# A change to a kernel

A Trainium2 kernel in raw Bass. Each change is traced through the code before it is run; then its result is given, and at the end why.

## The inputs

From the reference program:

~~~python
D_MODEL = 1024
BATCH = 1
SEQ = 2048
DEPTH = 1
DEC_BATCH = 1
DEC_SEQ = 512
PAST_LEN = 128
N_MIXERS = 4
D_FF = 4 * D_MODEL
EPS = 1e-6
POOL_WINDOWS = (2, 4, 8, 16)
N_POOL_GROUPS = len(POOL_WINDOWS)
POOL_GROUP = D_MODEL // N_POOL_GROUPS
CONV_WIDTH = 31
SGU_WIDTH = D_MODEL
SGU_HEADS = 4
SGU_HEAD_DIM = SGU_WIDTH // SGU_HEADS
SGU_CHUNK = 128
FNET_GROUPS = 4
FNET_GROUP = D_MODEL // FNET_GROUPS
N_POOL_LAYERS = (DEPTH - 0 + N_MIXERS - 1) // N_MIXERS
N_CONV_LAYERS = (DEPTH - 1 + N_MIXERS - 1) // N_MIXERS
N_SGU_LAYERS = (DEPTH - 2 + N_MIXERS - 1) // N_MIXERS
N_FNET_LAYERS = (DEPTH - 3 + N_MIXERS - 1) // N_MIXERS
kernel_name = "interleaved_pool_conv_sgu_fourier_encoder"
_drawn_inputs = setup_inputs
def setup_inputs(seed: int = 0) -> dict:
    key = jax.random.key(seed)
    ks = jax.random.split(key, 32)
    D = D_MODEL
    def nrm(k, shape, scale):
        return jax.random.normal(k, shape, jnp.float32) * scale
    def gain(k, shape):
        return 1.0 + 0.05 * jax.random.normal(k, shape, jnp.float32)
    return {
        "x_prompt": nrm(ks[0], (BATCH, SEQ, D), 1.0),
        "x_sample": nrm(ks[1], (DEC_BATCH, DEC_SEQ, D), 1.0),
        "norm_mix_g": gain(ks[2], (DEPTH, D)),
        "norm_mlp_g": gain(ks[3], (DEPTH, D)),
        "w_up": nrm(ks[4], (DEPTH, D, D_FF), D ** -0.5),
        "w_down": nrm(ks[5], (DEPTH, D_FF, D), D_FF ** -0.5),
        "final_norm_g": gain(ks[6], (D,)),
        "pool_w": nrm(ks[7], (N_POOL_LAYERS, N_POOL_GROUPS, POOL_GROUP, POOL_GROUP), POOL_GROUP ** -0.5),
        "pool_scale": gain(ks[8], (N_POOL_LAYERS, D)),
        "conv_w_in": nrm(ks[9], (N_CONV_LAYERS, D, 2 * D), D ** -0.5),
        "conv_b_in": nrm(ks[10], (N_CONV_LAYERS, 2 * D), 0.02),
        "conv_dw": nrm(ks[11], (N_CONV_LAYERS, CONV_WIDTH, D), CONV_WIDTH ** -0.5),
        "conv_dw_b": nrm(ks[12], (N_CONV_LAYERS, D), 0.02),
        "conv_ln_g": gain(ks[13], (N_CONV_LAYERS, D)),
        "conv_ln_b": nrm(ks[14], (N_CONV_LAYERS, D), 0.02),
        "conv_w_out": nrm(ks[15], (N_CONV_LAYERS, D, D), D ** -0.5),
        "conv_b_out": nrm(ks[16], (N_CONV_LAYERS, D), 0.02),
        "sgu_w_in": nrm(ks[17], (N_SGU_LAYERS, D, 2 * SGU_WIDTH), D ** -0.5),
        "sgu_b_in": nrm(ks[18], (N_SGU_LAYERS, 2 * SGU_WIDTH), 0.02),
        "sgu_ln_g": gain(ks[19], (N_SGU_LAYERS, SGU_WIDTH)),
        "sgu_ln_b": nrm(ks[20], (N_SGU_LAYERS, SGU_WIDTH), 0.02),
        "sgu_ws": nrm(ks[21], (N_SGU_LAYERS, SGU_HEADS, SGU_CHUNK, SGU_CHUNK), SGU_CHUNK ** -0.5),
        "sgu_bs": gain(ks[22], (N_SGU_LAYERS, SGU_HEADS, SGU_CHUNK)),
        "sgu_w_out": nrm(ks[23], (N_SGU_LAYERS, SGU_WIDTH, D), SGU_WIDTH ** -0.5),
        "sgu_b_out": nrm(ks[24], (N_SGU_LAYERS, D), 0.02),
        "fnet_w_out": nrm(ks[25], (N_FNET_LAYERS, D, D), D ** -0.5),
        "fnet_b_out": nrm(ks[26], (N_FNET_LAYERS, D), 0.02),
    }
def setup_inputs(seed=0):
    import zlib
    import numpy as np
    out = dict(_drawn_inputs(seed))
    spreads = {}
    factors = {}
    for name, (base, spread) in spreads.items():
        noise = np.random.default_rng([zlib.crc32(name.encode()), seed]).standard_normal(out[name].shape)
        drawn = base * np.exp(spread * noise) if base else spread * noise
        out[name] = __import__('jax').numpy.asarray(drawn.astype(out[name].dtype))
    for name, factor in factors.items():
        out[name] = (out[name] * factor).astype(out[name].dtype)
    return out
~~~

## The kernel

This version passes the check below. Parts that the changes do not touch are left out, as marked.

~~~python
from contextlib import ExitStack
import concourse.bass as bass
from concourse import mybir
from concourse.alu_op_type import AluOpType as ALU
P = 128
D = 1024
F = 4096
GT = 512
GROUPS = 5
EPS = 1e-6
WINDOWS = 4
WC = D // WINDOWS
CT = WC // P
HALO = 8
HT = GT + 2 * HALO
NORMS = GT // P + 1
FC = 256
CHUNKS = F // FC
FT = FC // P
DT = D // P
TT = GT // P
HALF = 512
NH = D // HALF
OUTS = TT * NH
RING = 4
MIX_PAIRS = WINDOWS
PAIRS = CHUNKS // 2
PAIR_OUTS = 2 * OUTS
MIX_PAIR_OUTS = PAIR_OUTS + TT
GROUP_OUTS = PAIRS * PAIR_OUTS + WINDOWS * TT
# ... lines 31 to 44 stand in the diff
        def sb(name, shape, dt=f32):
            return ctx.enter_context(nc.sbuf_tensor(name, shape, dt))
        def pb(name, shape):
# ... lines 48 to 61 stand in the diff
        a_lo = sb("a_lo", [P, 2, FT, GT], f32r)
        wd_last_hi = h2_hi[:, 0:FT * NH, :]
        wd_last_lo = h2_lo[:, 0:FT * NH, :]
        acc = sb("acc", [P, TT, D])
        xr = sb("xr", [P, TT, D])
        xh = sb("xh", [2 * HALO, D])
        xw = sb("xw", [P, NORMS, WC])
        ht = sb("ht", [P, CT, HT])
        sums = [sb(f"sums{i}", [P, CT, HT]) for i in range(2)]
        end_scale = sb("end_scale", [P, WINDOWS, CT, 2, HALO])
        dt_hi = sb("dt_hi", [P, CT, GT], f32r)
        dt_lo = sb("dt_lo", [P, CT, GT], f32r)
        junk = dt_hi[:, :, :].rearrange("p c t -> p (c t)")
        x1 = sb("x1", [P, TT, D])
        pw_hi = sb("pw_hi", [P, WINDOWS * CT, WC], f32r)
        pw_lo = sb("pw_lo", [P, WINDOWS * CT, WC], f32r)
        g_fin_b = sb("g_fin_b", [P, D])
        g_mix_c = sb("g_mix_c", [P, DT])
        g_mlp_c = sb("g_mlp_c", [P, DT])
        ident = sb("ident", [P, P])
        power = sb("power", [P, NORMS])
        eps = sb("eps", [P, NORMS])
        ms_x = sb("ms_x", [P, NORMS])
        me_x = sb("me_x", [P, NORMS])
        rs_x = sb("rs_x", [P, NORMS])
        ms_m = sb("ms_m", [P, TT])
        me_m = sb("me_m", [P, TT])
        rs_m = sb("rs_m", [P, TT])
        ms_f = sb("ms_f", [P, TT])
        me_f = sb("me_f", [P, TT])
# ... lines 92 to 100 stand in the diff
        const_set = sem("const_set")
# ... lines 102 to 108 stand in the diff
        wd_hi_done = sem("wd_hi_done")
        wd_lo_done = sem("wd_lo_done")
        up_done = sem("up_done")
        relu_done = sem("relu_done")
        square_done = sem("square_done")
        a_hi_done = sem("a_hi_done")
        a_lo_done = sem("a_lo_done")
        ring_full = sem("ring_full")
        ring_read = sem("ring_read")
# ... lines 118 to 123 stand in the diff
        xw_done = sem("xw_done")
        x_turned = sem("x_turned")
        ht_done = sem("ht_done")
        summed = sem("summed")
        diff_done = sem("diff_done")
        dt_hi_done = sem("dt_hi_done")
        dt_lo_done = sem("dt_lo_done")
        ms_m_done = sem("ms_m_done")
        me_m_done = sem("me_m_done")
        rs_m_done = sem("rs_m_done")
        x1n_done = sem("x1n_done")
# ... lines 135 to 140 left out
        final_done = sem("final_done")
        block = ctx.enter_context(nc.Block())
        def ring_base(g):
# ... lines 144 to 179 stand in the diff
            def load_halos(m):
                sp.dma_start(xh[:, :], halos[m]).then_inc(halo_in, 16)
            def load_ends(m):
                sp.dma_start(end_scale[:, :, :, :, :], ends[m]).then_inc(ends_in, 16)
            def store(g):
                for j in range(TT):
                    sp.wait_ge(final_done, TT * g + j + 1)
                    sp.dma_start(out[g, j * P:(j + 1) * P, :], acc[:, j, :]).then_inc(acc_moved, 16)
# ... lines 188 to 217 stand in the diff
                    step(n0 + CHUNKS - 1, CHUNKS - 1, 0)
# ... lines 219 to 230 stand in the diff
            group(GROUPS - 2, True, False)
            group(GROUPS - 1, False, False)
# ... lines 233 to 259 stand in the diff
                    if j > 0:
                        act.wait_ge(ms_x_done, NORMS * m + j)
                    rows, src = (P, xr[:, j, :]) if j < TT else (2 * HALO, xh[:, :])
                    mean_square(src, ms_x[0:rows, j:j + 1], rows).then_inc(ms_x_done, 1)
            def norm_rows(m, w):
                act.wait_ge(rs_x_done, m + 1)
                for j in range(NORMS):
# ... lines 267 to 275 stand in the diff
                    act.wait_ge(x_turned, TURNS * v + c + 1)
                    nc.scalar.copy(ht[:, c, HALO:HALO + GT], mix_ps[:, c, :]).then_inc(ht_done, 1)
                act.wait_ge(x_turned, TURNS * v + TURNS)
                both = ht[:, :, :].rearrange("p c (a b) -> p c a b", b=HALO)[:, :, 0:HT // HALO:HT // HALO - 1, :]
                src = mix_ps[:, 0, 0:CT * P].rearrange("p (c a b) -> p c a b", c=CT, b=HALO)[:, :, 0:2, :]
                nc.scalar.copy(both, src).then_inc(ht_done, 1)
            def split_pooled(m, w):
                act.wait_ge(diff_done, WINDOWS * m + w + 1)
                nc.scalar.copy(dt_hi[:, :, :], sums[w % 2][:, :, HALO:HALO + GT]).then_inc(dt_hi_done, 1)
            def mixed_stats(m, outs):
                act.wait_ge(ring_read, outs)
                for j in range(TT):
                    if j > 0:
                        act.wait_ge(ms_m_done, TT * m + j)
                    mean_square(x1[:, j, :], ms_m[:, j:j + 1]).then_inc(ms_m_done, 1)
            def norm_mixed(m):
                act.wait_ge(rs_m_done, m + 1)
                for j in range(TT):
                    nc.scalar.activation(xr[:, j, :], x1[:, j, :], ACT.Copy,
                                         scale=rs_m[:, j:j + 1]).then_inc(x1n_done, 1)
            def split_h2(m, d):
                act.wait_ge(transposed, DT * m + d + 1)
                nc.scalar.activation(h2_hi[:, d, :], mix_ps[:, d % 2, :], ACT.Copy,
                                     scale=g_mlp_c[:, d:d + 1]).then_inc(h2_hi_done, 1)
            def final_stats(g, outs_before):
                for j in range(TT):
                    act.wait_ge(ring_read, outs_before + NH * (j + 1))
# ... lines 303 to 357 stand in the diff
                outs = ring_base(g)
                for w in range(MIX_PAIRS):
# ... lines 360 to 386 stand in the diff
            with act.Fori(0, PAIRS - 1) as i:
# ... lines 388 to 395 stand in the diff
                nc.scalar.copy(wd_last_hi[:, NH * t:NH * (t + 1), :],
                               wd_raw[:, t, :].rearrange("p (h e) -> p h e", h=NH)).then_inc(wd_hi_done, 1)
# ... lines 398 to 407 stand in the diff
                    dve.wait_ge(wd_hi_done, FT * n + t + 1)
                    nc.vector.tensor_tensor(wd_lo[:, t, :], wd_raw[:, t, :], wd_hi[:, t, :].bitcast(f32),
                                            ALU.subtract).then_inc(wd_lo_done, 1)
# ... lines 411 to 420 left out
            def add_pooled(m, w, outs):
                for j in range(TT):
                    c = ds(w * WC, WC)
                    dve.wait_ge(ring_full, outs + j + 1)
# ... lines 425 to 431 stand in the diff
            def split_pooled(m, w):
                dve.wait_ge(dt_hi_done, WINDOWS * m + w + 1)
                nc.vector.tensor_tensor(dt_lo[:, :, :], sums[w % 2][:, :, HALO:HALO + GT],
                                        dt_hi[:, :, :].bitcast(f32), ALU.subtract).then_inc(dt_lo_done, 1)
            def split_h2(m, d):
                dve.wait_ge(h2_hi_done, DT * m + d + 1)
                nc.vector.scalar_tensor_tensor(h2_lo[:, d, :], mix_ps[:, d % 2, :], g_mlp_c[:, d:d + 1],
                                               h2_hi[:, d, :].bitcast(f32),
                                               ALU.mult, ALU.subtract).then_inc(h2_lo_done, 1)
            def finish(g, j):
                dve.wait_ge(rs_f_done, TT * g + j + 1)
                nc.vector.scalar_tensor_tensor(acc[:, j, :], acc[:, j, :], rs_f[:, j:j + 1], g_fin_b[:, :],
                                               ALU.mult, ALU.mult).then_inc(final_done, 1)
# ... lines 445 to 475 stand in the diff
            split_wu(1, 1)
            def step(n, slot, outs, after={}, first_of=None):
# ... lines 478 to 489 stand in the diff
                step(n, 0, outs, first_of=first_of)
                step(n + 1, 1, outs + OUTS)
            def mix_pair(g, w):
# ... lines 493 to 498 left out
            with dve.Fori(0, GROUPS - 1) as g:
# ... lines 500 to 504 left out
                    pair(n0 + 2 * i + 1, outs + WINDOWS * TT + i * PAIR_OUTS)
                n = n0 + CHUNKS - 1
                last = outs + GROUP_OUTS - PAIR_OUTS
# ... lines 508 to 521 stand in the diff
            g = GROUPS - 1
            n0 = CHUNKS * g
            pair(n0 + 1, LAST_BASE, first_of=g)
# ... lines 525 to 547 left out
        def _(pool):
# ... lines 549 to 564 left out
                rms(ms_m[:, :], me_m[:, :], rs_m[:, :], TT, me_m_done, m + 1, rs_m_done)
            def final_rms(g):
                for j in range(TT):
# ... lines 568 to 575 stand in the diff
                n0 = CHUNKS * g
# ... lines 577 to 583 stand in the diff
                with pool.Fori(2 * MIX_PAIRS + 1, CHUNKS) as i:
                    squares(n0 + i + 1)
                final_rms(g)
            n0 = CHUNKS * (GROUPS - 1)
            with pool.Fori(1, CHUNKS) as i:
                squares(n0 + i)
            final_rms(GROUPS - 1)
# ... lines 591 to 605 stand in the diff
                    pe.wait_ge(relu_done, FT * (n - 1) + t + 1)
                    up_tile(n, t)
# ... lines 608 to 624 left out
            def down(n, slot, outs, final=False, after={}):
                down_ready(n)
                for o in range(OUTS):
                    down_out(slot, outs, o, final)
                    for work in after.get(o, []):
# ... lines 630 to 636 stand in the diff
                                                   xw[:, j, c * P:(c + 1) * P], ident[:, :])
                    last.then_inc(x_turned, 1)
            def turn_halos(m, w):
                pe.wait_ge(ht_done, TURNS * (WINDOWS * m + w) + 1)
                for c in range(CT):
# ... lines 642 to 649 stand in the diff
                        pe.wait_ge(ring_read, outs + j + 1 - RING)
# ... lines 651 to 659 stand in the diff
                    pe.wait_ge(ht_done, TURNS * WINDOWS * (m + 1))
                else:
                    pe.wait_ge(h2_lo_done, DT * m + d - 1)
                for j in range(TT):
                    last = nc.tensor.transpose(mix_ps[:, d % 2, j * P:(j + 1) * P],
# ... lines 665 to 686 stand in the diff
            with pe.Fori(0, GROUPS - 1) as g:
                n0 = CHUNKS * g
                outs = ring_base(g)
# ... lines 690 to 706 left out
                    down(n, 1, outs_i + OUTS)
                n = n0 + CHUNKS - 1
# ... lines 709 to 721 stand in the diff
            n0 = CHUNKS * (GROUPS - 1)
            with pe.Fori(0, PAIRS - 1) as i:
# ... lines 724 to 736 left out
    scale = np.ones((GROUPS, WINDOWS, 2, HALO), np.float32)
# ... lines 738 to 744 left out
    scale = np.broadcast_to(scale[:, None, :, None], (GROUPS, P, WINDOWS, CT, 2, HALO))
    return np.ascontiguousarray(scale)
def kernel(x_prompt, x_sample, norm_mix_g, norm_mlp_g, w_up, w_down, final_norm_g, pool_w, pool_scale, **unused):
# ... lines 748 to 752 left out
    for seq in seqs:
        edge = np.zeros((HALO, D), np.float32)
        rows = np.concatenate([edge, seq, edge])
        for at in range(0, len(seq), GT):
            halos.append(np.concatenate([rows[at:at + HALO], rows[at + HALO + GT:at + HT]]))
# ... lines 758 to 765 stand in the diff
        "g_mlp": np.ascontiguousarray(np.asarray(norm_mlp_g)[0].reshape(DT, P).T),
        "g_fin": np.ascontiguousarray(np.asarray(final_norm_g)),
# ... lines 768 to 778 left out
~~~

## The check

Each version is built for the chip and then run in the instruction-level simulator with its race detector on. The run must end, and the outputs must be finite and agree with the reference within bounds. A version can fail by a data race, a semaphore race, a deadlock, NaN or inf, wrong values, a read of memory that it has not written, or a refusal by the build. The simulator fills memory that was never written with NaN and refuses most reads of bytes that still belong to an earlier tile.

## Change 1, to the kernel above

~~~diff
--- before.py
+++ after.py
@@ -31,14 +31,16 @@
 ACC_LOADS = 2 * 16
 FIRST_OUTS = WINDOWS * TT
 TURNS = CT + 1
+TURN_ORDER = (3, 2, 1, 0)
+POOL_ORDER = (3, 1, 0, 2)
+ACT_ROWS = (0, 1)
+DVE_ROWS = (2, 3)
 SUM_STEPS = [sum(v + 2 for v in range(w)) for w in range(WINDOWS + 1)]
 def build(nc, x, halos, w_up, w_down, pool_w, pool_scale, g_mix, g_mlp, g_fin, ends, ident_in, out):
     f32 = mybir.dt.float32
     f32r = mybir.dt.float32r
     ACT = mybir.ActivationFunctionType
     ds = bass.ds
-    w_up_v = w_up.rearrange("(t p) f -> p t f", p=P)
-    w_down_v = w_down.rearrange("(t p) d -> p t d", p=P)
     pool_w_v = pool_w.rearrange("g (t p) e -> p (g t) e", p=P)
     ctx = ExitStack()
     with ctx:
@@ -48,14 +50,20 @@
             return ctx.enter_context(nc.psum_tensor(name, shape, f32))
         def sem(name):
             return ctx.enter_context(nc.semaphore(name))
+        with ExitStack() as rooms:
+            def room(name, shape):
+                return rooms.enter_context(nc.sbuf_tensor(name, shape, f32))
+            first_rows = room("first_rows", [P, TT, D])
+            first_ht = [room(f"first_ht{w}", [P, CT, HT]) for w in range(WINDOWS - 1)]
+            first_sums = [[room(f"first_sums{w}{i}", [P, CT, HT]) for i in range(2)] for w in (1, 2)]
         h2_hi = sb("h2_hi", [P, DT, GT], f32r)
         h2_lo = sb("h2_lo", [P, DT, GT], f32r)
-        wu_raw = sb("wu_raw", [P, DT, FC])
-        wu_hi = sb("wu_hi", [P, DT, FC], f32r)
-        wu_lo = sb("wu_lo", [P, DT, FC], f32r)
-        wd_raw = sb("wd_raw", [P, FT, D])
         wd_hi = sb("wd_hi", [P, FT, D], f32r)
         wd_lo = sb("wd_lo", [P, FT, D], f32r)
+        wu_raw = sb("wu_raw", [P, FT, DT, P])
+        wu_hi = sb("wu_hi", [P, FT, DT, P], f32r)
+        wu_lo = sb("wu_lo", [P, FT, DT, P], f32r)
+        wd_raw = sb("wd_raw", [P, FT, D])
         relu = sb("relu", [P, FT, GT])
         square = sb("square", [P, FT, GT])
         a_hi = sb("a_hi", [P, 2, FT, GT], f32r)
@@ -92,9 +100,17 @@
         rs_f = sb("rs_f", [P, TT])
         pw_raw = acc[:, 0:2, :].rearrange("p a (b e) -> p (a b) e", e=WC)
         scale_b = acc[:, 2, :]
+        first_halos = relu[0:2 * HALO, :, :].rearrange("p c t -> p (c t)")
+        first_ht = first_ht + [ht]
+        first_room = [sums, *first_sums, sums]
+        first_dt = [(dt_hi[:, :, :], dt_lo[:, :, :]), (h2_hi[:, 0:CT, :], h2_hi[:, CT:2 * CT, :])]
         up_ps = pb("up_ps", [P, FT, HALF])
         ring_ps = pb("ring_ps", [P, RING, HALF])
         mix_ps = pb("mix_ps", [P, 2, HALF])
+        first_banks = [(mix_ps[:, 0, :], mix_ps[:, 1, :]), (ring_ps[:, 0, :], ring_ps[:, 1, :]),
+                       (ring_ps[:, 2, :], ring_ps[:, 3, :]), (up_ps[:, 1, :], mix_ps[:, 0, :])]
+        first_halo_bank = up_ps[:, 0, 0:WINDOWS * CT * 2 * HALO].rearrange(
+            "p (w c t) -> p w c t", w=WINDOWS, c=CT)
         acc_moved = sem("acc_moved")
         g_mix_in = sem("g_mix_in")
         gain_in = sem("gain_in")
@@ -102,7 +118,7 @@
         pool_scaled = sem("pool_scaled")
         pool_hi = sem("pool_hi")
         pool_lo = sem("pool_lo")
-        wu_in = sem("wu_in")
+        wu_in = [sem(f"wu_in{t}") for t in range(FT)]
         wu_hi_done = sem("wu_hi_done")
         wu_lo_done = sem("wu_lo_done")
         wd_in = sem("wd_in")
@@ -118,6 +134,9 @@
         xr_in = [sem(f"xr_in{j}") for j in range(TT)]
         halo_in = sem("halo_in")
         ends_in = sem("ends_in")
+        first_normed = [sem(f"first_normed{h}") for h in range(NH)]
+        first_summed = [sem(f"first_summed{w}") for w in range(WINDOWS)]
+        first_x1n = [sem(f"first_x1n{h}") for h in range(NH)]
         ms_x_done = sem("ms_x_done")
         me_x_done = sem("me_x_done")
         rs_x_done = sem("rs_x_done")
@@ -144,36 +163,42 @@
             return FIRST_OUTS + g * GROUP_OUTS
         LAST_BASE = ring_base(GROUPS - 1)
         MIX_END = MIX_PAIRS * MIX_PAIR_OUTS
-        def window_sums(engine, eng, m, w):
-            eng.wait_ge(ends_in, 16 * (m + 1))
-            eng.wait_ge(ht_done, TURNS * (WINDOWS * m + w + 1))
-            done = SUM_STEPS[WINDOWS] * m + SUM_STEPS[w]
+        def window_sums(engine, eng, w, ht, room, done_sem, done):
             src = ht
             for level in range(w + 1):
                 shift = 2 ** level
                 last = level == w
                 first = HALO - 2 ** w
                 n = GT + 2 ** (w + 1) - 2 * shift
-                dst, to = sums[level % 2], (2 ** w if last else 0)
+                dst, to = room[level % 2], (2 ** w if last else 0)
                 engine.tensor_tensor(dst[:, :, first + to:first + to + n], src[:, :, first:first + n],
-                                     src[:, :, first + shift:first + shift + n], ALU.add).then_inc(summed, 1)
+                                     src[:, :, first + shift:first + shift + n], ALU.add).then_inc(done_sem, 1)
                 done = done + 1
-                eng.wait_ge(summed, done)
+                eng.wait_ge(done_sem, done)
                 src = dst
             ends_of = src[:, :, HALO:HALO + GT].rearrange("p c (a b) -> p c a b", b=HALO)
             both = ends_of[:, :, 0:GT // HALO:GT // HALO - 1, :]
-            engine.tensor_tensor(both, both, end_scale[:, w, :, :, :], ALU.mult).then_inc(summed, 1)
+            engine.tensor_tensor(both, both, end_scale[:, w, :, :, :], ALU.mult).then_inc(done_sem, 1)
+        def sum_first(engine, eng, w):
+            eng.wait_ge(ends_in, 16)
+            eng.wait_ge(ht_done, TURNS * (TURN_ORDER.index(w) + 1))
+            window_sums(engine, eng, w, first_ht[w], first_room[w], first_summed[w], 0)
+        def pooled(w):
+            return first_room[w][w % 2][:, :, HALO:HALO + GT]
         @block.sync
         def _(sp):
-            def load_wu(n, k):
-                sp.dma_start(wu_raw[:, :, :], w_up_v[:, :, ds(k * FC, FC)]).then_inc(wu_in, 16)
-            def load_wd(n, k):
-                sp.dma_start(wd_raw[:, :, :], w_down_v[:, ds(k * FT, FT), :]).then_inc(wd_in, 16)
+            def load_wu(k, t):
+                sp.dma_start(wu_raw[:, t, :, :], w_up[k, t]).then_inc(wu_in[t], 16)
+            def next_wu(n, k):
+                for t in range(FT):
+                    sp.wait_ge(wu_lo_done, FT * (n - 1) + t + 1)
+                    load_wu(k, t)
+            def load_wd(k):
+                sp.dma_start(wd_raw[:, :, :], w_down[k]).then_inc(wd_in, 16)
             def step(n, k, k_next):
-                sp.wait_ge(wu_lo_done, 2 * n + 2)
-                load_wu(n + 1, k_next)
-                sp.wait_ge(wd_lo_done, 2 * n)
-                load_wd(n, k)
+                next_wu(n + 1, k_next)
+                sp.wait_ge(wd_lo_done, FT * n)
+                load_wd(k)
             def load_rows(m):
                 for j in range(TT):
                     sp.dma_start(xr[:, j, :], x[m, j * P:(j + 1) * P, :]).then_inc(xr_in[j], 16)
@@ -188,30 +213,35 @@
             def prefetch_rows(m):
                 sp.wait_ge(transposed, DT * m)
                 load_rows(m)
-                sp.wait_ge(xw_done, NORMS * WINDOWS * m)
+                sp.wait_ge(xw_done, NORMS * WINDOWS * (m - 1))
                 load_halos(m)
-                sp.wait_ge(summed, SUM_STEPS[WINDOWS] * m)
+                sp.wait_ge(summed, SUM_STEPS[WINDOWS] * (m - 1))
                 load_ends(m)
             load_rows(0)
             load_halos(0)
+            sp.dma_start(g_mix_c[:, :], g_mix).then_inc(g_mix_in, 16)
+            sp.dma_start(scale_b, pool_scale.partition_broadcast(P)).then_inc(acc_moved, 16)
+            sp.dma_start(pw_raw, pool_w_v).then_inc(acc_moved, 16)
+            sp.dma_start(ident[:, :], ident_in).then_inc(gain_in, 16)
             load_ends(0)
-            sp.dma_start(pw_raw, pool_w_v).then_inc(acc_moved, 16)
-            sp.dma_start(scale_b, pool_scale.partition_broadcast(P)).then_inc(acc_moved, 16)
-            sp.dma_start(g_mix_c[:, :], g_mix).then_inc(g_mix_in, 16)
             sp.dma_start(g_mlp_c[:, :], g_mlp).then_inc(gain_in, 16)
-            sp.dma_start(ident[:, :], ident_in).then_inc(gain_in, 16)
             sp.dma_start(g_fin_b[:, :], g_fin.partition_broadcast(P)).then_inc(gain_in, 16)
-            load_wu(0, 0)
-            load_wd(0, 0)
-            sp.wait_ge(wu_lo_done, 2)
-            load_wu(1, 1)
-            prefetch_rows(1)
-            sp.wait_ge(wu_lo_done, 4)
-            load_wu(2, 2)
+            for t in range(FT):
+                load_wu(0, t)
+            load_wd(0)
+            next_wu(1, 1)
+            sp.wait_ge(transposed, DT)
+            load_rows(1)
+            sp.wait_ge(first_normed[0], NORMS)
+            load_halos(1)
+            for w in range(WINDOWS):
+                sp.wait_ge(first_summed[w], w + 2)
+            load_ends(1)
+            next_wu(2, 2)
             def group(g, mixer, prefetch):
                 n0 = CHUNKS * g
                 sp.wait_ge(wd_lo_done, 2 * (n0 + 1))
-                load_wd(n0 + 1, 1)
+                load_wd(1)
                 with sp.Fori(2, CHUNKS - 1) as k:
                     step(n0 + k, k, k + 1)
                 if mixer:
@@ -219,12 +249,11 @@
                     step(n0 + CHUNKS, 0, 1)
                 else:
                     sp.wait_ge(wd_lo_done, 2 * (n0 + CHUNKS - 1))
-                    load_wd(n0 + CHUNKS - 1, CHUNKS - 1)
+                    load_wd(CHUNKS - 1)
                 if prefetch:
                     prefetch_rows(g + 2)
                 if mixer:
-                    sp.wait_ge(wu_lo_done, 2 * (n0 + CHUNKS + 2))
-                    load_wu(n0 + CHUNKS + 2, 2)
+                    next_wu(n0 + CHUNKS + 2, 2)
                 store(g)
             with sp.Fori(0, GROUPS - 2) as g:
                 group(g, True, True)
@@ -233,27 +262,29 @@
             sp.wait_ge(acc_moved, ACC_LOADS + 16 * TT * GROUPS)
         @block.scalar
         def _(act):
-            def split_wu(n):
-                for h in range(2):
-                    act.wait_ge(wu_in, 16 * (n + 1))
-                    act.wait_ge(up_done, FT * n)
-                    s = slice(h * DT // 2, (h + 1) * DT // 2)
-                    nc.scalar.copy(wu_hi[:, s, :], wu_raw[:, s, :]).then_inc(wu_hi_done, 1)
+            def split_wu(n, t, first=False):
+                act.wait_ge(wu_in[t], 16 * (n + 1))
+                if not first:
+                    act.wait_ge(up_done, FT * (n - 1) + t + 1)
+                nc.scalar.copy(wu_hi[:, t, :, :], wu_raw[:, t, :, :]).then_inc(wu_hi_done, 1)
             def split_wd(n, outs_before):
                 for t in range(FT):
                     act.wait_ge(wd_in, 16 * (n + 1))
                     act.wait_ge(ring_full, outs_before)
                     nc.scalar.copy(wd_hi[:, t, :], wd_raw[:, t, :]).then_inc(wd_hi_done, 1)
-            def activate(n, slot, first=False):
+            def activate(n, slot, t, first=False):
+                act.wait_ge(up_done, FT * n + t + 1)
+                if not first:
+                    act.wait_ge(square_done, FT * (n - 1) + t + 1)
+                nc.scalar.activation(relu[:, t, :], up_ps[:, t, :], ACT.Relu).then_inc(relu_done, 1)
+                act.wait_ge(relu_done, FT * n + t + 1)
+                nc.scalar.activation(a_hi[:, slot, t, :], relu[:, t, :], ACT.Square).then_inc(a_hi_done, 1)
+            def follow_up(n, slot, first=False):
                 for t in range(FT):
-                    act.wait_ge(up_done, FT * n + t + 1)
-                    if not first:
-                        act.wait_ge(square_done, FT * (n - 1) + t + 1)
-                    nc.scalar.activation(relu[:, t, :], up_ps[:, t, :], ACT.Relu).then_inc(relu_done, 1)
-                    act.wait_ge(relu_done, FT * n + t + 1)
-                    nc.scalar.activation(a_hi[:, slot, t, :], relu[:, t, :], ACT.Square).then_inc(a_hi_done, 1)
-            def mean_square(src, dst, rows=P):
-                return nc.scalar.activation(junk[0:rows, :], src, ACT.Square, scale=D ** -0.5, accum_out=dst)
+                    activate(n, slot, t, first)
+                    split_wu(n + 1, t)
+            def mean_square(src, dst, rows=P, squares=junk):
+                return nc.scalar.activation(squares[0:rows, :], src, ACT.Square, scale=D ** -0.5, accum_out=dst)
             def row_stats(m):
                 for j in range(NORMS):
                     act.wait_ge(xr_in[j] if j < TT else halo_in, 16 * (m + 1))
@@ -267,9 +298,6 @@
                     rows, src = (P, xr[:, j, ds(w * WC, WC)]) if j < TT else (2 * HALO, xh[:, ds(w * WC, WC)])
                     nc.scalar.activation(xw[0:rows, j, :], src, ACT.Copy,
                                          scale=rs_x[0:rows, j:j + 1]).then_inc(xw_done, 1)
-            def next_norm_rows(m, w):
-                act.wait_ge(x_turned, TURNS * (WINDOWS * m + w))
-                norm_rows(m, w)
             def keep_turned(m, w):
                 v = WINDOWS * m + w
                 for c in range(CT):
@@ -303,55 +331,79 @@
                     if j > 0:
                         act.wait_ge(ms_f_done, TT * g + j)
                     mean_square(acc[:, j, :], ms_f[:, j:j + 1]).then_inc(ms_f_done, 1)
-            act.wait_ge(const_set, 4)
-            row_stats(0)
-            norm_rows(0, 0)
-            for w in range(WINDOWS):
-                if w > 0:
-                    act.wait_ge(diff_done, w)
-                keep_turned(0, w)
-                if w + 1 < WINDOWS:
-                    next_norm_rows(0, w + 1)
-                if w == 0:
-                    for q in range(2):
-                        act.wait_ge(pool_scaled, 4 * q + 4)
-                        nc.scalar.copy(pw_hi[:, 4 * q:4 * q + 4, :],
-                                       pw_raw[:, 4 * q:4 * q + 4, :]).then_inc(pool_hi, 1)
-                else:
-                    act.wait_ge(ring_full, TT * w)
-                split_pooled(0, w)
-            for h in range(2):
-                act.wait_ge(wu_in, 16)
-                nc.scalar.copy(wu_hi[:, h * DT // 2:(h + 1) * DT // 2, :],
-                               wu_raw[:, h * DT // 2:(h + 1) * DT // 2, :]).then_inc(wu_hi_done, 1)
-            mixed_stats(0, FIRST_OUTS)
-            norm_mixed(0)
+            act.wait_ge(const_set, 3)
+            for j in ACT_ROWS:
+                act.wait_ge(xr_in[j], 16)
+                mean_square(xr[:, j, :], ms_x[:, j:j + 1], squares=first_rows[:, j, :]).then_inc(ms_x_done, 1)
+            act.wait_ge(halo_in, 16)
+            mean_square(xh[:, :], ms_x[0:2 * HALO, TT:TT + 1], 2 * HALO).then_inc(ms_x_done, 1)
+            def first_norm(h):
+                c = slice(h * HALF, (h + 1) * HALF)
+                act.wait_ge(rs_x_done, 1)
+                for j in ACT_ROWS:
+                    nc.scalar.activation(first_rows[:, j, c], xr[:, j, c], ACT.Copy,
+                                         scale=rs_x[:, j:j + 1]).then_inc(first_normed[h], 1)
+                nc.scalar.activation(first_halos[:, c], xh[:, c], ACT.Copy,
+                                     scale=rs_x[0:2 * HALO, TT:TT + 1]).then_inc(first_normed[h], 1)
+            def first_keep(i):
+                to = first_ht[TURN_ORDER[i]]
+                for c in range(CT):
+                    act.wait_ge(x_turned, TURNS * i + c + 1)
+                    nc.scalar.copy(to[:, c, HALO:HALO + GT], first_banks[i][c]).then_inc(ht_done, 1)
+                act.wait_ge(x_turned, TURNS * i + TURNS)
+                both = to[:, :, :].rearrange("p c (a b) -> p c a b", b=HALO)[:, :, 0:HT // HALO:HT // HALO - 1, :]
+                src = first_halo_bank[:, TURN_ORDER[i], :, :].rearrange("p c (a b) -> p c a b", b=HALO)
+                nc.scalar.copy(both, src).then_inc(ht_done, 1)
+            def first_split(i):
+                act.wait_ge(diff_done, i + 1)
+                if i > 1:
+                    act.wait_ge(ring_full, TT * (i - 1))
+                nc.scalar.copy(first_dt[i % 2][0], pooled(POOL_ORDER[i])).then_inc(dt_hi_done, 1)
+            first_norm(1)
+            first_keep(0)
+            first_keep(1)
+            first_norm(0)
+            first_keep(2)
+            first_keep(3)
+            for q in range(2):
+                act.wait_ge(pool_scaled, 4 * q + 4)
+                nc.scalar.copy(pw_hi[:, 4 * q:4 * q + 4, :], pw_raw[:, 4 * q:4 * q + 4, :]).then_inc(pool_hi, 1)
+            first_split(0)
+            first_split(1)
+            for t in range(FT):
+                split_wu(0, t, first=True)
+            first_split(2)
+            first_split(3)
+            act.wait_ge(ring_read, FIRST_OUTS)
+            for j in ACT_ROWS:
+                mean_square(x1[:, j, :], ms_m[:, j:j + 1], squares=first_rows[:, j, :]).then_inc(ms_m_done, 1)
+            act.wait_ge(rs_m_done, 1)
+            for h in range(NH):
+                c = slice(h * HALF, (h + 1) * HALF)
+                for j in ACT_ROWS:
+                    nc.scalar.activation(xr[:, j, c], x1[:, j, c], ACT.Copy,
+                                         scale=rs_m[:, j:j + 1]).then_inc(first_x1n[h], 1)
             act.wait_ge(gain_in, 48)
             for d in range(DT):
                 split_h2(0, d)
-            activate(0, 0, first=True)
-            split_wu(1)
+            follow_up(0, 0, first=True)
             def pair(n, outs):
                 split_wd(n - 1, outs)
-                activate(n, 1)
-                split_wu(n + 1)
+                follow_up(n, 1)
                 split_wd(n, outs + OUTS)
-                activate(n + 1, 0)
-                split_wu(n + 2)
+                follow_up(n + 1, 0)
             def mix_pair(g, w):
                 n = CHUNKS * g + 2 * w + 1
                 outs = ring_base(g) + w * MIX_PAIR_OUTS
                 split_wd(n - 1, outs)
                 if w == 0:
                     row_stats(g + 1)
-                activate(n, 1)
-                split_wu(n + 1)
-                next_norm_rows(g + 1, w)
+                follow_up(n, 1)
+                norm_rows(g + 1, w)
                 act.wait_ge(dt_lo_done, WINDOWS * (g + 1) + w)
                 keep_turned(g + 1, w)
                 split_wd(n, outs + OUTS)
-                activate(n + 1, 0)
-                split_wu(n + 2)
+                follow_up(n + 1, 0)
                 split_pooled(g + 1, w)
             with act.Fori(0, GROUPS - 1) as g:
                 n0 = CHUNKS * g
@@ -360,27 +412,26 @@
                     mix_pair(g, w)
                 n = n0 + 2 * MIX_PAIRS + 1
                 split_wd(n - 1, outs + MIX_END)
-                activate(n, 1)
-                split_wu(n + 1)
+                follow_up(n, 1)
                 mixed_stats(g + 1, outs + MIX_END)
                 norm_mixed(g + 1)
                 split_wd(n, outs + MIX_END + OUTS)
-                activate(n + 1, 0)
-                split_wu(n + 2)
+                follow_up(n + 1, 0)
                 with act.Fori(1, PAIRS - 1 - MIX_PAIRS) as i:
                     pair(n0 + 2 * (i + MIX_PAIRS) + 1, outs + MIX_END + i * PAIR_OUTS)
                 last = outs + GROUP_OUTS - PAIR_OUTS
                 n = n0 + CHUNKS - 1
                 split_wd(n - 1, last)
-                activate(n, 1)
+                activate(n, 1, 0)
+                split_wu(n + 1, 0)
+                activate(n, 1, 1)
                 split_h2(g + 1, 0)
                 split_h2(g + 1, 1)
-                split_wu(n + 1)
+                split_wu(n + 1, 1)
                 for d in range(2, DT):
                     split_h2(g + 1, d)
                 split_wd(n, last + OUTS)
-                activate(n + 1, 0)
-                split_wu(n + 2)
+                follow_up(n + 1, 0)
                 final_stats(g, last + OUTS)
                 act.wait_ge(ms_f_done, TT * (g + 1))
             n0 = CHUNKS * (GROUPS - 1)
@@ -388,8 +439,9 @@
                 pair(n0 + 2 * i + 1, LAST_BASE + i * PAIR_OUTS)
             last = LAST_BASE + (PAIRS - 1) * PAIR_OUTS
             split_wd(n0 + CHUNKS - 2, last)
-            activate(n0 + CHUNKS - 1, 1)
             n = n0 + CHUNKS - 1
+            for t in range(FT):
+                activate(n, 1, t)
             for t in range(FT):
                 act.wait_ge(wd_in, 16 * (n + 1))
                 act.wait_ge(up_done, FT * (n + 1))
@@ -398,10 +450,9 @@
             final_stats(GROUPS - 1, last + OUTS)
         @block.vector
         def _(dve):
-            def split_wu(n, h):
-                s = slice(h * DT // 2, (h + 1) * DT // 2)
-                dve.wait_ge(wu_hi_done, 2 * n + h + 1)
-                nc.vector.tensor_tensor(wu_lo[:, s, :], wu_raw[:, s, :], wu_hi[:, s, :].bitcast(f32),
+            def split_wu(n, t):
+                dve.wait_ge(wu_hi_done, FT * n + t + 1)
+                nc.vector.tensor_tensor(wu_lo[:, t, :, :], wu_raw[:, t, :, :], wu_hi[:, t, :, :].bitcast(f32),
                                         ALU.subtract).then_inc(wu_lo_done, 1)
             def split_wd(n):
                 for t in range(FT):
@@ -425,7 +476,7 @@
                     nc.vector.tensor_tensor(x1[:, j, c], ring_ps[:, j, 0:WC], xr[:, j, c],
                                             ALU.add).then_inc(ring_read, 1)
             def subtract_own(m, w):
-                dve.wait_ge(summed, SUM_STEPS[WINDOWS] * m + SUM_STEPS[w + 1])
+                dve.wait_ge(summed, SUM_STEPS[WINDOWS] * (m - 1) + SUM_STEPS[w + 1])
                 s = sums[w % 2][:, :, HALO:HALO + GT]
                 nc.vector.scalar_tensor_tensor(s, s, 0.5 ** (w + 1), ht[:, :, HALO:HALO + GT],
                                                ALU.mult, ALU.subtract).then_inc(diff_done, 1)
@@ -445,31 +496,65 @@
             nc.vector.memset(power[:, :], -0.5).then_inc(const_set, 1)
             nc.vector.memset(eps[:, :], EPS).then_inc(const_set, 1)
             nc.vector.memset(ms_x[:, :], 1.0).then_inc(const_set, 1)
+            for j in DVE_ROWS:
+                dve.wait_ge(xr_in[j], 16)
+                if j == DVE_ROWS[0]:
+                    dve.wait_ge(const_set, 3)
+                nc.vector.scalar_tensor_tensor(first_rows[:, j, :], xr[:, j, :], 1.0 / D, xr[:, j, :],
+                                               ALU.mult, ALU.mult,
+                                               accum_out=ms_x[:, j:j + 1]).then_inc(ms_x_done, 1)
             nc.vector.memset(xw[:, TT, :], 0.0).then_inc(const_set, 1)
+            for h in (1, 0):
+                c = slice(h * HALF, (h + 1) * HALF)
+                for j in DVE_ROWS:
+                    dve.wait_ge(rs_x_done, 1)
+                    nc.vector.tensor_scalar(first_rows[:, j, c], xr[:, j, c], rs_x[:, j:j + 1], None,
+                                            ALU.mult).then_inc(first_normed[h], 1)
             dve.wait_ge(acc_moved, ACC_LOADS)
             dve.wait_ge(g_mix_in, 16)
             for q in range(WINDOWS * CT):
                 nc.vector.scalar_tensor_tensor(pw_raw[:, q, :], pw_raw[:, q, :], g_mix_c[:, q:q + 1],
                                                scale_b[:, (q // CT) * WC:(q // CT + 1) * WC],
                                                ALU.mult, ALU.mult).then_inc(pool_scaled, 1)
-            for w in range(WINDOWS):
-                if w > 0:
-                    dve.wait_ge(dt_lo_done, w)
-                window_sums(nc.vector, dve, 0, w)
-                subtract_own(0, w)
-                if w == 0:
-                    for q in range(2):
-                        s = slice(4 * q, 4 * q + 4)
-                        dve.wait_ge(pool_hi, q + 1)
-                        nc.vector.tensor_tensor(pw_lo[:, s, :], pw_raw[:, s, :], pw_hi[:, s, :].bitcast(f32),
-                                                ALU.subtract).then_inc(pool_lo, 1)
-                split_pooled(0, w)
-                if w > 0:
-                    add_pooled(0, w - 1, (w - 1) * TT)
-            add_pooled(0, WINDOWS - 1, FIRST_OUTS - TT)
+            def first_subtract(i):
+                w = POOL_ORDER[i]
+                dve.wait_ge(first_summed[w], w + 2)
+                nc.vector.scalar_tensor_tensor(pooled(w), pooled(w), 0.5 ** (w + 1),
+                                               first_ht[w][:, :, HALO:HALO + GT],
+                                               ALU.mult, ALU.subtract).then_inc(diff_done, 1)
+            def first_split(i):
+                dve.wait_ge(dt_hi_done, i + 1)
+                hi, lo = first_dt[i % 2]
+                nc.vector.tensor_tensor(lo, pooled(POOL_ORDER[i]), hi.bitcast(f32),
+                                        ALU.subtract).then_inc(dt_lo_done, 1)
+            sum_first(nc.vector, dve, POOL_ORDER[0])
+            first_subtract(0)
+            sum_first(nc.vector, dve, POOL_ORDER[1])
+            first_subtract(1)
+            first_split(0)
+            dve.wait_ge(dt_lo_done, 1)
+            sum_first(nc.vector, dve, POOL_ORDER[2])
+            first_subtract(2)
+            first_split(1)
+            add_pooled(0, POOL_ORDER[0], 0)
+            first_split(2)
+            first_subtract(3)
+            add_pooled(0, POOL_ORDER[1], TT)
+            first_split(3)
+            add_pooled(0, POOL_ORDER[2], 2 * TT)
+            add_pooled(0, POOL_ORDER[3], 3 * TT)
+            dve.wait_ge(ring_read, FIRST_OUTS)
+            for j in DVE_ROWS:
+                nc.vector.scalar_tensor_tensor(first_rows[:, j, :], x1[:, j, :], 1.0 / D, x1[:, j, :],
+                                               ALU.mult, ALU.mult,
+                                               accum_out=ms_m[:, j:j + 1]).then_inc(ms_m_done, 1)
+            for h in range(NH):
+                c = slice(h * HALF, (h + 1) * HALF)
+                for j in DVE_ROWS:
+                    dve.wait_ge(rs_m_done, 1)
+                    nc.vector.tensor_scalar(xr[:, j, c], x1[:, j, c], rs_m[:, j:j + 1], None,
+                                            ALU.mult).then_inc(first_x1n[h], 1)
             dve.wait_ge(gain_in, 48)
-            split_wu(0, 0)
-            split_wu(0, 1)
             for d in range(DT):
                 split_h2(0, d)
             split_wu(1, 0)
@@ -478,12 +563,13 @@
                 split_wd(n - 1)
                 for t in range(FT):
                     split_a(n - 1, slot, t)
+                split_wu(n + 1, 0)
                 if first_of is not None:
                     dve.wait_ge(acc_moved, ACC_LOADS + 16 * TT * first_of)
                 for o in range(OUTS):
                     add_down(outs, o, acc if first_of is None else x1)
-                    if o < 2:
-                        split_wu(n + 1, o)
+                    if o == 0:
+                        split_wu(n + 1, 1)
                     for work in after.get(o, []):
                         work()
             def pair(n, outs, first_of=None):
@@ -508,14 +594,15 @@
                 split_wd(n - 1)
                 split_a(n - 1, 0, 0)
                 split_a(n - 1, 0, 1)
+                split_wu(n + 1, 0)
                 split_h2(g + 1, 0)
                 split_h2(g + 1, 1)
                 for o in range(OUTS):
                     add_down(last, o)
-                    if o < 2:
-                        split_wu(n + 1, o)
-                    if o + 2 < DT:
-                        split_h2(g + 1, o + 2)
+                    if o == 0:
+                        split_wu(n + 1, 1)
+                    elif o + 1 < DT:
+                        split_h2(g + 1, o + 1)
                 step(n + 1, 1, last + OUTS,
                      {NH * (j + 2) - 1: [lambda j=j: finish(g, j)] for j in range(TT - 1)})
                 finish(g, TT - 1)
@@ -568,8 +655,23 @@
                     c = slice(j, j + 1)
                     pool.wait_ge(ms_f_done, TT * g + j + 1)
                     rms(ms_f[:, c], me_f[:, c], rs_f[:, c], 1, me_f_done, TT * g + j + 1, rs_f_done)
-            pool.wait_ge(const_set, 4)
+            def next_sums(m, w):
+                pool.wait_ge(ends_in, 16 * (m + 1))
+                pool.wait_ge(ht_done, TURNS * (WINDOWS * m + w + 1))
+                window_sums(nc.gpsimd, pool, w, ht, sums, summed,
+                            SUM_STEPS[WINDOWS] * (m - 1) + SUM_STEPS[w])
+            pool.wait_ge(const_set, 3)
             row_rms(0)
+            sum_first(nc.gpsimd, pool, 2)
+            for q in range(2):
+                s = slice(4 * q, 4 * q + 4)
+                pool.wait_ge(pool_hi, q + 1)
+                nc.gpsimd.tensor_tensor(pw_lo[:, s, :], pw_raw[:, s, :], pw_hi[:, s, :].bitcast(f32),
+                                        ALU.subtract).then_inc(pool_lo, 1)
+            for t in range(FT):
+                pool.wait_ge(wu_hi_done, t + 1)
+                nc.gpsimd.tensor_tensor(wu_lo[:, t, :, :], wu_raw[:, t, :, :], wu_hi[:, t, :, :].bitcast(f32),
+                                        ALU.subtract).then_inc(wu_lo_done, 1)
             mixed_rms(0)
             squares(0, first=True)
             with pool.Fori(0, GROUPS - 1) as g:
@@ -577,7 +679,7 @@
                 row_rms(g + 1)
                 for w in range(MIX_PAIRS):
                     squares(n0 + 2 * w + 1)
-                    window_sums(nc.gpsimd, pool, g + 1, w)
+                    next_sums(g + 1, w)
                     squares(n0 + 2 * w + 2)
                 squares(n0 + 2 * MIX_PAIRS + 1)
                 mixed_rms(g + 1)
@@ -591,15 +693,13 @@
         @block.tensor
         def _(pe):
             def up_tile(n, t, each=lambda d: None):
-                c = slice(t * P, (t + 1) * P)
+                pe.wait_ge(wu_lo_done, FT * n + t + 1)
                 for d in range(DT):
-                    if t == 0 and d % (DT // 2) == 0:
-                        pe.wait_ge(wu_lo_done, 2 * n + d // (DT // 2) + 1)
                     each(d)
                     o = up_ps[:, t, :]
-                    nc.tensor.matmul(o, wu_hi[:, d, c], h2_hi[:, d, :], start=(d == 0), stop=False)
-                    nc.tensor.matmul(o, wu_hi[:, d, c], h2_lo[:, d, :], start=False, stop=False)
-                    last = nc.tensor.matmul(o, wu_lo[:, d, c], h2_hi[:, d, :], start=False, stop=(d == DT - 1))
+                    nc.tensor.matmul(o, wu_hi[:, t, d, :], h2_hi[:, d, :], start=(d == 0), stop=False)
+                    nc.tensor.matmul(o, wu_hi[:, t, d, :], h2_lo[:, d, :], start=False, stop=False)
+                    last = nc.tensor.matmul(o, wu_lo[:, t, d, :], h2_hi[:, d, :], start=False, stop=(d == DT - 1))
                 last.then_inc(up_done, 1)
             def up(n):
                 for t in range(FT):
@@ -630,7 +730,7 @@
                         work()
             def turn_window(m, w):
                 v = WINDOWS * m + w
-                pe.wait_ge(xw_done, NORMS * (v + 1))
+                pe.wait_ge(xw_done, NORMS * (v + 1 - WINDOWS))
                 for c in range(CT):
                     for j in range(TT):
                         last = nc.tensor.transpose(mix_ps[:, c, j * P:(j + 1) * P],
@@ -642,8 +742,9 @@
                     last = nc.tensor.transpose(mix_ps[:, 0, c * P:(c + 1) * P],
                                                xw[:, TT, c * P:(c + 1) * P], ident[:, :])
                 last.then_inc(x_turned, 1)
-            def pool_out(m, w, outs, first=False):
-                pe.wait_ge(dt_lo_done, WINDOWS * m + w + 1)
+            def pool_out(m, w, outs, dt=(dt_hi, dt_lo), place=None, first=False):
+                hi, lo = dt
+                pe.wait_ge(dt_lo_done, WINDOWS * m + (w if place is None else place) + 1)
                 for j in range(TT):
                     r = slice(j * P, (j + 1) * P)
                     if not first:
@@ -651,9 +752,9 @@
                     dst = ring_ps[:, j, 0:WC]
                     for c in range(CT):
                         q = w * CT + c
-                        nc.tensor.matmul(dst, dt_hi[:, c, r], pw_hi[:, q, :], start=(c == 0), stop=False)
-                        nc.tensor.matmul(dst, dt_hi[:, c, r], pw_lo[:, q, :], start=False, stop=False)
-                        last = nc.tensor.matmul(dst, dt_lo[:, c, r], pw_hi[:, q, :], start=False, stop=(c == CT - 1))
+                        nc.tensor.matmul(dst, hi[:, c, r], pw_hi[:, q, :], start=(c == 0), stop=False)
+                        nc.tensor.matmul(dst, hi[:, c, r], pw_lo[:, q, :], start=False, stop=False)
+                        last = nc.tensor.matmul(dst, lo[:, c, r], pw_hi[:, q, :], start=False, stop=(c == CT - 1))
                     last.then_inc(ring_full, 1)
             def transpose(m, d):
                 if d < 2:
@@ -665,22 +766,35 @@
                                                xr[:, j, d * P:(d + 1) * P], ident[:, :])
                 last.then_inc(transposed, 1)
             pe.wait_ge(gain_in, 48)
-            for w in range(WINDOWS):
-                if w > 0:
-                    pe.wait_ge(ht_done, TURNS * w)
-                turn_window(0, w)
-                turn_halos(0, w)
-                if w == 1:
-                    pe.wait_ge(pool_lo, 2)
-                if w > 0:
-                    pool_out(0, w - 1, (w - 1) * TT, first=(w == 1))
-            pool_out(0, WINDOWS - 1, FIRST_OUTS - TT)
-            pe.wait_ge(x1n_done, TT)
-            transpose(0, 0)
-            transpose(0, 1)
+            for i, w in enumerate(TURN_ORDER):
+                pe.wait_ge(first_normed[w // 2], NORMS)
+                for c in range(CT):
+                    if (i, c) == (WINDOWS - 1, CT - 1):
+                        pe.wait_ge(ht_done, 1)
+                    ch = slice(w * WC + c * P, w * WC + (c + 1) * P)
+                    for j in range(TT):
+                        last = nc.tensor.transpose(first_banks[i][c][:, j * P:(j + 1) * P],
+                                                   first_rows[:, j, ch], ident[:, :])
+                    last.then_inc(x_turned, 1)
+                if i > 0:
+                    pe.wait_ge(ht_done, TURNS * i)
+                for c in range(CT):
+                    ch = slice(w * WC + c * P, w * WC + (c + 1) * P)
+                    last = nc.tensor.transpose(first_halo_bank[:, w, c, :], first_halos[:, ch],
+                                               ident[0:2 * HALO, 0:2 * HALO])
+                last.then_inc(x_turned, 1)
+            pe.wait_ge(ht_done, TURNS * WINDOWS)
+            pe.wait_ge(pool_lo, 2)
+            for i, w in enumerate(POOL_ORDER):
+                pool_out(0, w, i * TT, dt=first_dt[i % 2], place=i, first=(i == 0))
+            def first_transpose(d):
+                pe.wait_ge(first_x1n[d // (DT // NH)], TT)
+                transpose(0, d)
+            first_transpose(0)
+            first_transpose(1)
             def next_tile(d):
                 if d + 2 < DT:
-                    transpose(0, d + 2)
+                    first_transpose(d + 2)
                 pe.wait_ge(h2_lo_done, d + 1)
             up_tile(0, 0, next_tile)
             up_tile(0, 1)
@@ -709,13 +823,13 @@
                 last = outs + GROUP_OUTS - PAIR_OUTS
                 up(n)
                 down_ready(n - 1)
-                pe.wait_ge(x1n_done, TT * (g + 2))
+                pe.wait_ge(x1n_done, TT * (g + 1))
                 transpose(g + 1, 0)
                 transpose(g + 1, 1)
                 for o in range(OUTS):
                     down_out(0, last, o)
-                    if o + 2 < DT:
-                        transpose(g + 1, o + 2)
+                    if 0 < o < DT - 1:
+                        transpose(g + 1, o + 1)
                 pe.wait_ge(h2_lo_done, DT * (g + 2))
                 up(n + 1)
                 down(n, 1, last + OUTS)
@@ -758,8 +872,8 @@
     arrays = {
         "x": np.concatenate(seqs).reshape(GROUPS, GT, D),
         "halos": np.stack(halos),
-        "w_up": np.ascontiguousarray(np.asarray(w_up)[0]),
-        "w_down": np.ascontiguousarray(np.asarray(w_down)[0]),
+        "w_up": np.ascontiguousarray(np.asarray(w_up)[0].reshape(DT, P, CHUNKS, FT, P).transpose(2, 3, 1, 0, 4)),
+        "w_down": np.ascontiguousarray(np.asarray(w_down)[0].reshape(CHUNKS, FT, P, D).transpose(0, 2, 1, 3)),
         "pool_w": np.ascontiguousarray(np.asarray(pool_w)[0]),
         "pool_scale": np.ascontiguousarray(np.asarray(pool_scale)[0]),
         "g_mix": np.ascontiguousarray(np.asarray(norm_mix_g)[0].reshape(DT, P).T),
~~~

### Trace

1. Hunks in order.
   - New orders and row splits; `w_up_v` and `w_down_v` go.
   - A freed scope `rooms` holds `first_rows`, `first_ht`, `first_sums`; `wd_hi` and `wd_lo` move ahead of `wu_raw`, which becomes `[P, FT, DT, P]`.
   - Aliases `first_halos`, `first_dt`, `first_banks`, `first_halo_bank`; semaphores `wu_in[t]`, `first_normed`, `first_summed`, `first_x1n`.
   - `window_sums` takes its room and semaphore.
   - The sync queue loads weights per tile and prefetches group 1 by new waits.
   - Scalar: `follow_up`, a new first group, `next_norm_rows` gone.
   - Vector: half the first norms, three of four windows, and earlier `split_wu(n + 1, 0)`.
   - GpSimd: window 2, `pw_lo`, first `wu_lo`.
   - Tensor: new first turns, shifted `xw_done` and `x1n_done`, shifted last-pair transposes. Host arrays are re-laid.

2. Bytes of the rooms. `first_rows` takes 16384, three `first_ht` take 3 × 4224 = 12672, four `first_sums` take 16896; the end is 45952. Over them lie `h2_hi` 0–16384, `h2_lo` to 32768, `wd_hi` to 40960, `wd_lo` to 49152. `wu_raw` starts past the rooms, so the early `load_wu(0, t)` does not hit them. `wd_raw`, `relu`, `ht` and `sums` are beyond too. Peak space does not grow.

3. Does `first_dt[1]` damage rows still being turned? It covers `h2_hi` slices 0–3, which are bytes of `first_rows` 0 and 1. Scalar writes it in `first_split(1)`, after `first_keep(3)` has waited `x_turned` 12, so every turn has ended. Vector writes the low part only after `dt_hi_done` 2.

4. First statistics. `ms_x_done` gets 2 + 1 from Scalar and 2 from Vector, 5 = NORMS. The columns differ, and both engines wait `const_set` 3 after the `ms_x` memset. Scratch outputs use separate rows. The fourth memset, `xw[:, TT, :]`, is waited for by nobody directly. Its first neighbour is `norm_rows(1, 0)`, after Scalar waited `ring_read` 16, raised by later Vector instructions; the Trainium skill states that the Vector queue is strict FIFO. Ordered.

5. First turns. `first_normed[h]` needs 5: Scalar 2 rows plus the halo, Vector 2. Windows 3 and 2 use h = 1, windows 1 and 0 use h = 0. Scalar does `first_norm(1)`, keeps 0 and 1, then `first_norm(0)`; the Tensor queue needs `first_normed[0]` only at i = 2, and its i = 1 halos need `ht_done` 3 from keep 0. No cycle.

6. PSUM banks in the turns. i = 0 uses mix 0 and 1; i = 1 ring 0 and 1; i = 2 ring 2 and 3; i = 3 up 1 and mix 0. Reuse of mix 0 has `pe.wait_ge(ht_done, 1)`. Halos of every window share bank up 0, columns 0–127. Could Scalar read window 3's halos while window 2's are written? The Tensor queue waits `TURNS * i` = 3, 6, 9 before them, and keep i−1's last increment is the halo copy. Closed. Afterwards `ht_done` 12 precedes any pooled matmul into the ring, and up banks follow still later.

7. Halo shapes: `first_halos[:, ch]` is [16, 128], the identity [16, 16], output [128, 16]. The keep copies c × 2 × 8 into blocks 0 and 65 of 66. Right.

8. Window sums. Window 3 (Vector) waits `ht_done` 3, uses `ht` and `sums`, result `sums[1]`. Window 1 waits 9, with its own room. Window 0 waits 12, writes `sums[0]` only, so window 3's result stays. Window 2 (GpSimd) waits 6. Each reaches `first_summed[w]` = w + 2, and `first_subtract(3)` waits 4. All operands are in SBUF.

9. Pooled outputs. `dt_lo_done` 1..4 match places 0..3. `first_split(2)` overwrites `dt_hi` after `ring_full` 4 and `diff_done` 3; Vector's `first_split(0)` comes before the third subtract. `first_split(3)` waits `ring_full` 8 and `diff_done` 4, behind Vector's `first_split(1)`. Vector's run: split 1, add place 0, split 2, subtract, add place 1, split 3. Add place 0 needs `ring_full` 1–4, from a pool_out with `first=True` and no ring wait; place 1 waits `ring_read` 1. Each is reachable. `pw_hi` precedes Scalar's splits and GpSimd's `pw_lo` follows, so `pool_lo` 2 arrives.

10. Norm of the mixed rows. Both engines wait `ring_read` 16, so `xr` and `dt` readers are finished. `ms_m_done` totals 4, `first_x1n[h]` totals 4. Vector's scratch is `first_rows` 2 and 3, and `h2_hi` slices 4–7 are written only after `transposed`, which follows those increments. Does `scalar_tensor_tensor` with `accum_out` overwrite or add to `ms_x`? The Trainium skill does not say; the code treats it as the sum, and nothing printed contradicts it.

11. `wu_lo_done` gets increments from two engines. Can Vector's `split_wu(1, 0)` stand in for GpSimd's tile 1 at the wait for 2? Vector first waited `rs_m_done` 1, raised by `mixed_rms(0)` behind both GpSimd subtractions. On GpSimd every core takes instructions FIFO and completion joins all eight, so both had finished. Closed. Vector's write of `wu_lo` tile 0 follows `wu_hi_done` 3, hence `up_done` 1.

12. Steady flow, n = 5. Scalar: relu(5,0), then `split_wu(6, 0)`, waiting `up_done` 11 and `wu_in[0]` 112. That load waits `wu_lo_done` 11, Vector's step(4) before any add. Vector step(5) does `split_wu(6, 0)`, add 0, `split_wu(6, 1)`. `up(6)` waits 13 and 14. The Tensor queue issues `up(5)` before the outputs step(5) adds, so no loop closes.

13. Last pair of a group. Transposes 2..7 run at o = 1..6, Vector's `split_h2` 2..7 at o = 1..6. Transpose 4 at o = 3 needs `h2_lo_done` 3, given at o = 1. Scalar's `split_wu(n + 1, 1)` sits before `split_h2` 2 and needs only `up_done` and a load released by the earlier step. No deadlock.

14. Shifted counts. m = 1, w = 0: `xw_done` 5, `summed` base 0, `x1n_done` 4 at g = 0. Prefetch m = 2 waits 20 and 14. The removed `x_turned` wait before `norm_rows` is covered: the preceding `keep_turned` waited through `TURNS * v + TURNS`. Rewriting `ht` in m = 1 waits `dt_lo_done` 4.

15. Sync prefetch of group 1: `xr` after `transposed` 8; `xh` after all five `first_normed[0]`; `end_scale` after every `first_summed`. None needs chunk 2's weights. Layouts: `w_up[k, t]` gives [p, d, f] for row 128d + p, column 256k + 128t + f; `w_down[k]` gives [p, t, d]. Both fit. The tails at 525–547 and the DRAM declarations are left out.

16. The riskiest new access is memory under the freed rooms, above all `first_dt[1]` over `first_rows`, closed by the `x_turned` 12 wait in `first_keep(3)`. Next is the shared `wu_lo_done`, closed by `rs_m_done`. Residual doubt is the builder's view of freed tensors, f32r output on GpSimd and the accumulator form. The forecast is a pass.

Verdict before the run: it passes the check (chance of passing: 78 in 100).

### Result

The version passed the check.

## Why change 1 passed

A near version failed with a data race:

~~~text
PsumBankConflict: PSUM bank conflict (core 0): Activation READ(up_ps) and the earlier PE WRITE(up_ps) both use PSUM bank 0, partitions 0-31, and nothing orders them: the earlier instruction is PE instruction #20 and engine Activation is only synchronized with PE instructions through #10.
Prior Instruction I-2991 :  PE Matmult out=[dt.float32@up_ps_set+80:[[1024, 128], [1, 16]]] in=[dt.float32@ident_set:[[128, 16], [1, 16]], dt.float32@relu_set+640:[[1024, 16], [1, 128]]] start_tensor_calc=True stop_tensor_calc=True is_transpose=True tile_size=(32, 128) tile_position=(0, 0)  update:S[x_turned]++1
[cut]
~~~

From that version to this one:

~~~diff
--- before.py
+++ after.py
@@ -777,4 +777,6 @@
                                                    first_rows[:, j, ch], ident[:, :])
                     last.then_inc(x_turned, 1)
+                if i > 0:
+                    pe.wait_ge(ht_done, TURNS * i)
                 for c in range(CT):
                     ch = slice(w * WC + c * P, w * WC + (c + 1) * P)
~~~

All four windows' halo turns write one PSUM bank: `first_halo_bank` is `up_ps[:, 0, ...]`, columns 0–127. The Scalar engine reads that bank at the end of each `first_keep(i)`. `pe.wait_ge(ht_done, TURNS * i)` makes the Tensor queue wait 3, 6 and 9, the counts those halo copies complete, before the next window's halos are written.

The near version lacks exactly that wait. Each window takes 8 row transposes and 2 halo transposes, so PE instruction #10 ends window 3 and #20 is the second halo turn of window 2. Its offset agrees: (2·2 + 1)·16 = 80. The message says Activation is synchronized only through #10, which matches `act.wait_ge(x_turned, TURNS * i + TURNS)` at i = 0. The reader is therefore likely the halo copy of `first_keep(0)`, which takes columns 96–127.

The columns are disjoint, but that gives no protection. The Trainium skill's PSUM page states that a TensorE write and a ScalarE read at once in one bank and 32-partition quadrant raise `PSUM_COLLISION`, whichever bytes they touch. The message applies the same bank rule. Neither version was run on a chip.

The trace in hindsight. The forecast was right. Step 6 decided it: it asked about window 3's halos being read while window 2's are written, and closed the question with the wait that the near version lacks. Step 16 ranked the reused room memory above this bank, although the bank is where the near version broke. Step 2 listed the rooms under `h2_lo`, `wd_hi` and `wd_lo` without tracing the order of those reuses. Steps 4 and 11 lean on GpSimd's `rms` helper, whose body is left out. In step 10 the accumulator form was left as a guess. The pass settles, for the checker, that form, the GpSimd f32r output and the builder's acceptance of the freed tensors; it settles nothing about the chip.

To carry over. When a change packs several small transposes into one PSUM bank at disjoint columns while the Scalar engine drains them one by one, check that each new TensorE write waits for the previous drain of that bank, not merely for the same columns.
